# A change to a kernel

A Trainium2 kernel in raw Bass for eight cores. Each change is traced through the code before it is run; then its result is given, and at the end why.

## The inputs

From the reference program:

~~~python
D_MODEL = 1024
BATCH = 16
SEQ = 256
DEPTH = 1
DEC_BATCH = 8
DEC_SEQ = 1024
GRID_W = 64
CHUNK = 64
EPS = 1e-6
N_MOD = 9
D_FF = 2816
GLA_HEADS = 4
GLA_DK = 128
GLA_DV = 256
GLA_LOWRANK = 16
GLA_TAU = 16.0
GLA_QK = GLA_HEADS * GLA_DK
GLA_V = GLA_HEADS * GLA_DV
SSD_HEADS = 16
SSD_HEAD_DIM = 64
SSD_GROUPS = 2
SSD_STATE = 128
SSD_INNER = SSD_HEADS * SSD_HEAD_DIM
SSD_BC = SSD_GROUPS * SSD_STATE
SSD_CONV_DIM = SSD_INNER + 2 * SSD_BC
CONV_K = 3
D_MIX = GLA_V + SSD_INNER
IN_SIZES = (GLA_QK, GLA_QK, GLA_V, GLA_V, GLA_LOWRANK, GLA_LOWRANK,
            SSD_INNER, SSD_CONV_DIM, SSD_HEADS, SSD_HEADS)
N_IN = sum(IN_SIZES)
def setup_inputs(seed: int = 0) -> dict:
    key = jax.random.key(seed)
    ks = jax.random.split(key, 32)
    f32 = jnp.float32
    nrm = lambda k, shape, scale: jax.random.normal(k, shape, f32) * scale
    dt0 = jnp.exp(jax.random.uniform(ks[20], (DEPTH, 2, SSD_HEADS), f32,
                                     math.log(1e-3), math.log(1e-1)))
    return {
        'x_prompt': nrm(ks[0], (BATCH, SEQ, D_MODEL), 1.0),
        'x_sample': nrm(ks[1], (DEC_BATCH, DEC_SEQ, D_MODEL), 1.0),
        'state_gla': nrm(ks[2], (DEC_BATCH, DEPTH, 2, GLA_HEADS, GLA_DK, GLA_DV), 1.0),
        'state_ssd': nrm(ks[3], (DEC_BATCH, DEPTH, 2, SSD_HEADS, SSD_HEAD_DIM, SSD_STATE), 0.1),
        'c': nrm(ks[4], (DEC_BATCH, D_MODEL), 1.0),
        'c_ctx': nrm(ks[5], (D_MODEL,), 1.0),
        'norm_ffn1': 1.0 + nrm(ks[6], (DEPTH, D_MODEL), 0.02),
        'norm_mix': 1.0 + nrm(ks[7], (DEPTH, D_MODEL), 0.02),
        'norm_ffn2': 1.0 + nrm(ks[8], (DEPTH, D_MODEL), 0.02),
        'w_mod': nrm(ks[9], (DEPTH, D_MODEL, N_MOD * D_MODEL), 0.5 * D_MODEL ** -0.5),
        'b_mod': nrm(ks[10], (DEPTH, N_MOD * D_MODEL), 0.02),
        'ffn1_w_in': nrm(ks[11], (DEPTH, D_MODEL, 2 * D_FF), D_MODEL ** -0.5),
        'ffn1_w_out': nrm(ks[12], (DEPTH, D_FF, D_MODEL), D_FF ** -0.5),
        'ffn2_w_in': nrm(ks[13], (DEPTH, D_MODEL, 2 * D_FF), D_MODEL ** -0.5),
        'ffn2_w_out': nrm(ks[14], (DEPTH, D_FF, D_MODEL), D_FF ** -0.5),
        'w_in': nrm(ks[15], (DEPTH, D_MODEL, N_IN), D_MODEL ** -0.5),
        'gla_w_a2': nrm(ks[16], (DEPTH, 2, GLA_LOWRANK, GLA_QK), GLA_LOWRANK ** -0.5),
        'gla_b_a': nrm(ks[17], (DEPTH, 2, GLA_QK), 0.1),
        'gla_norm_w': 1.0 + nrm(ks[18], (DEPTH, GLA_DV), 0.02),
        'conv_w': nrm(ks[19], (DEPTH, CONV_K, CONV_K, SSD_CONV_DIM), 1.0 / CONV_K),
        'conv_b': nrm(ks[21], (DEPTH, SSD_CONV_DIM), 0.02),
        'dt_bias': dt0 + jnp.log(-jnp.expm1(-dt0)),
        'a_log': jnp.log(jax.random.uniform(ks[22], (DEPTH, 2, SSD_HEADS), f32, 1.0, 16.0)),
        'd_skip': 1.0 + nrm(ks[23], (DEPTH, SSD_HEADS), 0.1),
        'ssd_norm_w': 1.0 + nrm(ks[24], (DEPTH, SSD_INNER), 0.02),
        'w_out': nrm(ks[25], (DEPTH, D_MIX, D_MODEL), D_MIX ** -0.5),
        'final_norm': 1.0 + nrm(ks[26], (D_MODEL,), 0.02),
    }
~~~

## The kernel

This version passes the check below. Parts that the changes do not touch are left out, as marked.

~~~python
import contextlib
import numpy as np
import concourse.bass as bass
import concourse.mybir as mybir
from concourse.bass_utils import run_bass_kernel_spmd
F32 = mybir.dt.float32
BF16 = mybir.dt.bfloat16
AF = mybir.ActivationFunctionType
ALU = mybir.AluOpType
D = 1024
TOK = 1536
NCH = 12
# ... lines 13 to 15 left out
SB_BYTES = 206 * 1024
def _esize(dt):
    return 2 if dt == BF16 else 4
class Signals:
# ... lines 20 to 30 left out
    def inc(self, name, *key):
        return self._up(1, name, key)
    def dma(self, name, *key):
        return self._up(16, name, key)
    def at(self, name, *key):
        value = self.table[(name,) + key] if self.table else 1
        return self._sem(name), value
# ... lines 38 to 45 left out
    def take(self, b, kind, *key):
        before = self.last.get(b)
        self.last[b] = (kind,) + key
        self.noted[(kind,) + key] = b
        if before is None:
            return []
        name = self.freed[before[0]]
        sem, value = self.sig.at(name, *before[1:])
        if self.known.get(name, 0) >= value:
            return []
        self.known[name] = value
        return [(sem, value)]
    def ap(self, b):
        return self.ps[:, b * 512:(b + 1) * 512]
    def of(self, kind, *key):
        return self.ap(self.table[(kind,) + key] if self.table else 0)
class Room:
    def __init__(self, sb, base, size):
        self.sb, self.base, self.size, self.off = sb, base, size, 0
    def take(self, nelem, dt, align=512):
        self.off = (self.off + align - 1) // align * align
        o = self.base + self.off
        self.off += nelem * _esize(dt)
        assert self.off <= self.size, (self.off, self.size)
        return view(self.sb, o, nelem, dt)
def view(sb, off, nelem, dt):
    a = sb[:, off // 4:(off + nelem * _esize(dt)) // 4]
    return a if dt == F32 else a.bitcast(dt)
# ... lines 74 to 92 left out
def program(table):
    nc = bass.Bass("TRN2", target_bir_lowering=False)
    def din(name, shape):
        return nc.dram_tensor(name, list(shape), F32, kind="ExternalInput").ap()
    def dout(name, shape):
        return nc.dram_tensor(name, list(shape), F32, kind="ExternalOutput").ap()
# ... lines 99 to 115 left out
    dsk = din("d_skip", [1, 16])
# ... lines 117 to 122 left out
    with contextlib.ExitStack() as es:
        sb = es.enter_context(nc.sbuf_tensor("SB", [128, SB_BYTES // 4], F32))
        ps = es.enter_context(nc.psum_tensor("PS", [128, 4096], F32))
        sig = Signals(nc, es, table.get("signals", {}))
        at, inc, dma = sig.at, sig.inc, sig.dma
        banks = Banks(ps, sig, table.get("banks", {}), {
            "rt": "cols", "mod": "modT", "x0": "xT0", "x1": "xT1", "ss": "rs_ln", "g": "sgt", "u": "actT", "o": "xres",
# ... lines 130 to 136 stand in the diff
        hT = A.take(8 * TOK, BF16).rearrange("p (k t) -> p k t", k=8)
        cst = A.take(NCONST * 128, F32)
        cstb = A.take(NCONST * 128, BF16)
        identF = cst[:, 0:128]
        onesF = cst[:, 7 * 128:8 * 128]
        identB, triFb, triBb, onesB = (cstb[:, i * 128:(i + 1) * 128] for i in (0, 2, 4, 7))
# ... lines 143 to 158 left out
        o_stage = (A.off + 511) // 512 * 512
        stage = [A.take(1024, F32) for _ in range(2)]
        sq8 = view(sb, o_stage, 8 * 512, BF16).rearrange("p (k t) -> p k t", k=8)
        arena0 = (A.off + 511) // 512 * 512
# ... lines 163 to 169 stand in the diff
        actT = FA.take(22 * TOK, BF16).rearrange("p (j t) -> p j t", j=22)
        FA.off = 0
# ... lines 172 to 181 left out
            def take(self, key, until):
                i = self.turn % NSLOT
                self.turn += 1
                before, self.until[i] = self.until[i], until
                self.noted[key] = i
                return i, ([at(*before)] if before else [])
            def of(self, key, k, ncol):
                i = self.past[key] if self.past else 0
                return view(sb, slot_off[i], k * ncol, BF16).rearrange("p (k c) -> p k c", k=k)
# ... lines 191 to 193 left out
        MA = Room(sb, arena0, ARENA - BC_BYTES)
        negm = [cstb[:, (9 + d) * 128:(10 + d) * 128].unsqueeze(1).to_broadcast([128, 4, 128]) for d in range(2)]
        snw_bc = bcT[:, 0:1024]
# ... lines 197 to 202 stand in the diff
        D2b = [cstb[:, 640:768], cstb[:, 768:896]]
        tri2b = cstb[:, 1024:1152]
        ENDS = [slice(REF, 128, 127 - REF), slice(0, REF + 1, REF)]
        class Mix:
            def __init__(self, w, T0, NT, seqs, v, is2d):
# ... lines 208 to 216 left out
                MM = Room(sb, o_mm, 20480) if is2d else Room(sb, arena0 + ARENA - BC_BYTES - 20480, 20480)
# ... lines 218 to 235 left out
                o_front = MA.off
# ... lines 237 to 283 left out
                self.T_scr = [MM.take(512, BF16).rearrange("p (h t) -> p h t", h=4) for _ in range(2)]
                self.T_xw = [[MM.take(512, BF16) for _ in range(2)] for _ in seqs]
                if not is2d:
                    self.ssacc = MM.take(2 * NCK, F32, 256)
# ... lines 288 to 300 stand in the diff
                self.sst = MA.take(NCK, F32, 256)
                self.rsd = MA.take(NCK, F32, 256)
                self.T_yn = [MA.take(512, BF16) for _ in range(2)]
                if is2d:
# ... lines 305 to 334 left out
            def xc(self, j):
# ... lines 336 to 346 left out
            def scan_chunk(self, si, d, i):
                cs = self.seqs[si][0]
                return cs[i] if d == 0 else cs[-1 - i]
            def zs(self, g, c):
                own = self.NCK // 2
                if c >= own:
                    if self.is2d:
                        return hT[:, 2 * (c - own):2 * (c - own) + 2, 0:512].bitcast(F32)
                    z = self.z_own[:, 512 * (c - own):512 * (c - own + 1)]
                elif c > 0:
                    z = self.yz[g][:, 2 * c:2 * c + 2, :].rearrange("p c f -> p (c f)").bitcast(F32)
                else:
                    z = cst[:, 640:1152]
                return z.rearrange("p (j f) -> p j f", j=2)
# ... lines 361 to 364 left out
            def first(self, d, c):
                return any(init == "zero" and c == (cs[0] if d == 0 else cs[-1]) for cs, init, _ in self.seqs)
            def steps(self, i):
                for si, (cs, init, oidx) in enumerate(self.seqs):
                    for d in range(2):
# ... lines 370 to 375 stand in the diff
               Mix(1, 512, 1024, [(list(range(8)), "load", None)], 1, True)]
        v3 = lambda a: a.rearrange("p (h q) -> p h q", h=8)
        bc3 = lambda a: a.unsqueeze(2).to_broadcast([128, 8, 64])
        f128 = lambda a: a.rearrange("p (c f) -> p c f", f=128)
        f256 = lambda a: a.rearrange("p (c f) -> p c f", f=256)
        f8 = lambda a: a.rearrange("p (c h) -> p c h", h=8)
# ... lines 382 to 390 left out
        def pe_prog(e):
            def begin(kind, *key, bank=None):
                b = banks.next() if bank is None else bank
                for w in banks.take(b, kind, *key):
                    e.wait_ge(*w)
                return banks.ap(b)
            def acc(out, pairs):
                last = len(pairs) - 1
                for i, (lhsT, rhs) in enumerate(pairs):
                    ins = e.matmul(out, lhsT, rhs, start=(i == 0), stop=(i == last))
                return ins
# ... lines 402 to 494 left out
            def begin_front(kind, *key):
                return begin(kind, *key, bank=3 + banks.next(5))
# ... lines 497 to 574 left out
            def ssd_project(M, g, tiles):
                for j, tl in tiles:
                    if tl == 0 and j in (0, 4):
                        e.wait_ge(*slots.landed(("X" if j == 0 else "BC", M.w, g)))
# ... lines 579 to 587 stand in the diff
                    e.wait_ge(*at("diag", w, g, j))
                    for tl in range(NTL):
                        bk = begin("cv", w, g, j, tl)
                        acc(M.rows(bk), [(M.diag[j % 2][:, ti, :], M.pad_at(j, tl, ky - 1, kx - 1))
                                         for ti, (ky, kx) in enumerate(M.taps)]).then_inc(*inc("f_cv", w, g, j, tl))
                e.wait_ge(*slots.landed(("Z", w, g)))
                sZ = slots.of(("Z", w, g), 8, 512)
                for c in range(NCK):
                    bz = begin("bz", w, g, c)
                    acc(bz, [(hT[:, k, M.chunk(c)], sZ[:, k, :]) for k in range(8)]).then_inc(*inc("f_bz", w, g, c))
                    if c % 4 == 0:
                        e.wait_ge(*at("xc", w, g, 5, c // 4))
# ... lines 600 to 603 left out
                for c4 in range(NCK // 4):
                    bt = begin("bt", w, g, c4).bitcast(BF16)
                    for cc in range(4):
                        c = c4 * 4 + cc
# ... lines 608 to 636 stand in the diff
                    return (2, 3, 7)[misc[0] % 3]
                def st_A(u):
                    c, d, half = u
                    c0 = d * 16 + 8 * g + 4 * half
                    bb = begin("bb", w, g, u, bank=M.units.index(u) % 2)
                    e.matmul(bb.rearrange("p (h t) -> p h t", h=4), identB, negm[d], start=True, stop=False)
                    for h4 in range(4):
# ... lines 644 to 646 left out
                        ins = e.matmul(o_, M.dtal[:, c, c0 + h4:c0 + h4 + 1].to_broadcast([128, 128]), TRIb[d],
                                       start=False, stop=(h4 == 3))
# ... lines 649 to 684 stand in the diff
                    for h4 in range(4):
                        hh = half * 4 + h4
# ... lines 687 to 692 stand in the diff
            def ssd_out(M):
# ... lines 694 to 736 left out
            for M in MIX:
# ... lines 738 to 743 stand in the diff
                        if h < 4:
# ... lines 745 to 757 left out
        def act_prog(e):
# ... lines 759 to 815 left out
            def gla_back(M, h, s):
# ... lines 817 to 830 left out
                for c2 in M.po_s.get(s - 1, ()):
# ... lines 832 to 839 left out
                    e.activation(sq[:, 4:6], sq[:, 2:4], AF.Exp, scale=-0.5).then_inc(*inc("grstd", w, h, c2))
# ... lines 841 to 845 left out
            def ssd_pad(M, g, tiles):
                for j, tl in tiles:
                    if (j, tl) == (0, 0):
# ... lines 849 to 857 stand in the diff
                    for tl in range(NTL):
                        e.wait_ge(*at("f_cv", w, g, j, tl))
                        e.activation(M.xc(j)[:, tl * 512:(tl + 1) * 512], banks.of("cv", w, g, j, tl), AF.Silu,
                                     bias=colsB[:, 108 + ci:109 + ci]).then_inc(*inc("xc", w, g, j, tl))
                for c in range(NCK):
                    e.wait_ge(*at("f_bz", w, g, c))
                    e.activation(M.zs(g, c), f256(banks.of("bz", w, g, c)), AF.Silu).then_inc(*inc("zs", w, g, c))
                    if c % 2 == 1:
# ... lines 866 to 878 stand in the diff
                def exps(ui, u):
                    c, d, half = u
                    e.wait_ge(*at("f_bb", w, g, u))
                    if ui >= 2:
                        e.wait_ge(*at("scr", w, g, M.units[ui - 2]))
                    for h4 in range(4):
                        hh = half * 4 + h4
                        ins = e.activation(M.T_eL[ui % 2][:, h4, :], banks.of("bb", w, g, u)[:, h4 * 128:(h4 + 1) * 128],
                                           AF.Exp, bias=M.SM[:, d, 0, c, hh:hh + 1])
# ... lines 888 to 900 stand in the diff
                    if ui < M.nstep:
                        store_states(ui)
                    for c in M.at_slot(ui, 4):
                        e.wait_ge(*at("yz", w, g, c))
# ... lines 905 to 933 left out
            for M in MIX:
                w = M.w
                e.wait_ge(*at("dt_raw", w))
                e.activation(M.dt, M.dt, AF.Exp).then_inc(*inc("dt_e", w))
                e.wait_ge(*at("dt_e", w))
                e.activation(M.dt, M.dt, AF.Ln, bias=1.0).then_inc(*inc("dt", w))
# ... lines 940 to 945 stand in the diff
                        if h < 4:
# ... lines 947 to 985 left out
        def dve_prog(e):
# ... lines 987 to 1061 left out
            def gla_front(M, h, s):
# ... lines 1063 to 1076 left out
                for d, c4 in M.d1_s.get(s - 1, ()):
                    n = 2 * c4 + d
                    Eq, Ek, cs = M.T_Eq[n % 2], M.T_Ek[n % 2], slice(c4 * 4, c4 * 4 + 4)
# ... lines 1080 to 1100 left out
                for c4 in M.kt_s.get(s - 1, ()):
                    cs = slice(c4 * 4, c4 * 4 + 4)
# ... lines 1103 to 1113 left out
            def gla_back(M, h, s):
                w, b = M.w, h % 2
                for i in M.chain_s.get(s, ()):
                    for si, d, c, on in M.steps(i):
                        if not on:
                            continue
                        S = M.Sg[si][d]
# ... lines 1121 to 1152 left out
            def ssd_diag(M, g, j):
                ci, nt = M.conv_channel(g, j), len(M.taps)
                o = (M.taps[0][0] * 3 + M.taps[0][1]) * 12 + ci
                if j >= 2:
                    e.wait_ge(*at("f_cv", M.w, g, j - 2, M.NTL - 1))
# ... lines 1158 to 1166 stand in the diff
                    ssd_diag(M, g, 1)
                for j in range(2, 6):
                    ssd_diag(M, g, j)
                for c in range(0, NCK, 2):
                    e.wait_ge(*at("f_xt0", w, g, c))
                    e.tensor_copy(M.x_tok[:, c, :], banks.of("xt0", w, g, c).bitcast(BF16)[:, 0:512]) \
                        .then_inc(*inc("xtok0", w, g, c))
                for c4 in range(NCK // 4):
# ... lines 1175 to 1198 stand in the diff
                            if i > 0:
                                e.wait_ge(*at("f_rec", w, g, si, d, i - 1))
                            e.tensor_tensor(v3(M.T_xw[si][d]), v3(M.x_tok[:, c, :]), bc3(M.SM[:, d, 2, c, :]), ALU.mult) \
                                .then_inc(*inc("xw", w, g, si, d, i))
# ... lines 1203 to 1240 stand in the diff
                weighted_x(0)
                for ui in range(len(M.units) + 4):
                    if ui < len(M.units):
                        u = M.units[ui]
                        c, d, half = u
                        if ui % 16 == 0:
                            e.wait_ge(*at("CB", w, g, c // 4))
                        e.wait_ge(*at("eL", w, g, u))
                        if ui >= 2:
                            e.wait_ge(*at("f_scr", w, g, M.units[ui - 2]))
                        e.tensor_tensor(M.T_scr[ui % 2], M.T_eL[ui % 2], M.CB[:, c, :].unsqueeze(1).to_broadcast([128, 4, 128]),
                                        ALU.mult).then_inc(*inc("scr", w, g, u))
                    if ui + 1 < M.nstep and len(M.seqs) == 1:
                        weighted_x(ui + 1)
                    if ui < M.nstep:
# ... lines 1256 to 1263 stand in the diff
                        gated(c)
            def ssd_out(M):
                w, NCK = M.w, M.NCK
                e.wait_ge(*at("ssq", w, 1, NCK - 1))
                e.tensor_tensor(M.sst, M.ssacc[:, 0:NCK], M.ssacc[:, NCK:2 * NCK], ALU.add).then_inc(*inc("sst", w))
# ... lines 1269 to 1294 left out
                                  banks.of("x0", c).rearrange("p (k t) -> p k t", k=4)).then_inc(*inc("xT0", c))
            for n, (lo, hi) in enumerate(((0, 256), (256, 768), (768, 1280), (1280, 1360))):
# ... lines 1297 to 1302 stand in the diff
            x_tile(2)
            e.wait_ge(*at("aexp"))
            e.tensor_scalar(a_bc, a_bc, -1.0, None, ALU.mult).then_inc(*inc("a_bc"))
# ... lines 1306 to 1313 left out
            for M in MIX:
# ... lines 1315 to 1326 left out
                e.tensor_tensor(M.dt, banks.of("dtp", w)[:, 0:NCK * 32].rearrange("p (c h) -> p c h", h=32), c32(dtb_bc),
                                ALU.add).then_inc(*inc("dt_raw", w))
                e.wait_ge(*at("dt", w))
                e.tensor_tensor(M.dta, M.dt, c32(a_bc), ALU.mult).then_inc(*inc("dta", w))
                e.wait_ge(*at("dta", w))
                e.tensor_copy(M.dtah, M.dta).then_inc(*inc("dtah", w))
                e.wait_ge(*at("dtah", w))
                e.tensor_tensor(M.dtal, M.dta, M.dtah, ALU.subtract).then_inc(*inc("dtal", w))
                e.wait_ge(*at("dtal", w))
# ... lines 1336 to 1341 stand in the diff
                            gla_back(M, h - 1, s)
# ... lines 1343 to 1354 left out
        def pool_prog(e):
            def load(key, k, pieces, until):
# ... lines 1357 to 1369 left out
            def ffn(i):
# ... lines 1371 to 1376 left out
                for m in range(8):
# ... lines 1378 to 1406 stand in the diff
                    load(("wo", M.w, part, blk), nk, [w_out[row0:row0 + nk * 128, blk * ncol:(blk + 1) * ncol]],
# ... lines 1408 to 1422 left out
            for M in MIX:
# ... lines 1424 to 1444 left out
                for g in range(2):
# ... lines 1446 to 1454 stand in the diff
            e.dma_start(out=rtA[0:120, :], in_=rt[0:120, :]).then_inc(*dma("consts", 1))
            e.dma_start(out=rtB[0:120, :], in_=rt[120:240, :]).then_inc(*dma("consts", 2))
            for n, (lo, src) in enumerate(((0, gnw), (256, snw), (1280, dsk), (1296, dtb), (1328, alog))):
                e.dma_start(out=rowtab[0:1, lo:lo + src.shape[1]], in_=src).then_inc(*dma("rows", n))
            for c in range(NCH):
                e.dma_start(out=xst[c], in_=xin[c * 128:(c + 1) * 128, :]).then_inc(*dma("x%d" % (c // 4), c))
            for M in MIX:
                w = M.w
                for h in range(4):
                    for si, (cs, init, oidx) in enumerate(M.seqs):
                        for d in range(2):
                            if init == "load":
                                e.wait_ge(*(at("Sgst", w, h - 1, si, 1, M.nstep - 1) if h else at("yz", 0, 1, 0)))
                                e.dma_start(out=M.Sg[si][d], in_=sg_in[d, h]).then_inc(*dma("sg_ld%d" % d, w, h))
                    for si, (cs, init, oidx) in enumerate(M.seqs):
                        for d in range(2):
                            if oidx is not None:
                                e.wait_ge(*at("Sfin", w, h, si, d))
                                e.dma_start(out=nsg_out[oidx, d, h], in_=M.Sg[si][d]).then_inc(*dma("nsg", w, h, si, d))
                for g in range(2):
# ... lines 1475 to 1492 stand in the diff
                e.dma_start(out=y_out[c * 128:(c + 1) * 128, :], in_=stage[c % 2]).then_inc(*dma("y%d" % (c % 2), c))
            e.wait_ge(*at("nsg", 0, 3, 1, 1))
            e.wait_ge(*at("nss", 0, 1, 1, 1, 3))
# ... lines 1496 to 1504 left out
def build():
    _, table = program({})
    nc, _ = program(table)
# ... lines 1508 to 1547 left out
def kernel(**inputs):
# ... lines 1549 to 1556 left out
    nsg = np.zeros((16, 1, 2, 4, 128, 256), np.float32)
    nss = np.zeros((16, 1, 2, 16, 64, 128), np.float32)
# ... lines 1559 to 1566 left out
~~~

## The check

Each version is built for the chip and then run in the instruction-level simulator with its race detector on. The run must end, and the outputs must be finite and agree with the reference within bounds. A version can fail by a data race, a semaphore race, a deadlock, NaN or inf, wrong values, a read of memory that it has not written, or a refusal by the build. The simulator fills memory that was never written with NaN and refuses most reads of bytes that still belong to an earlier tile.

## Change 1, to the kernel above

~~~diff
--- before.py
+++ after.py
@@ -130,7 +130,7 @@
             "row": "bcT", "af": "afT", "dtp": "dt_raw", "q": "qT", "k": "kT", "kt": "kit", "vr": "rs",
             "gate": "gate_e", "d1": "Ek", "cF": "cF", "cB": "comb", "kv": "Sg", "po": "og",
             "ot": "oT", "xc": "pad", "cv": "xc", "xt0": "xtok0", "xt1": "xtok1", "bt": "btok", "cum": "cumS", "cb": "CB",
-            "sin": "Sinit", "rec": "Srec", "sout": "stg", "bb": "eL", "yin": "yadd", "byf": "t1", "byb": "t2",
+            "rec": "Srec", "str": "Sst", "bb": "eL", "yin": "yadd", "byf": "t1", "byb": "t2",
             "bz": "zs", "yt0": "yT0", "yt1": "yT1", "yo0": "yst0", "yo1": "yst1"})
         A = Room(sb, 0, SB_BYTES)
         xT = A.take(8 * TOK, F32).rearrange("p (k t) -> p k t", k=8)
@@ -163,7 +163,7 @@
         ARENA = SB_BYTES - arena0
         BC_BYTES = 9 * 512
         FA = Room(sb, arena0, ARENA - BC_BYTES)
-        bcT = view(sb, arena0 + ARENA - BC_BYTES, 1104, F32)
+        bcT = view(sb, arena0 + ARENA - BC_BYTES, 1124, F32)
         rowtab = hT[:, 6:8, :].bitcast(F32).rearrange("p k t -> p (k t)")[:, 0:1360]
         wa2 = cst[:, 128:384].bitcast(BF16)
         gnw_bc = cst[:, 1152:1408]
@@ -197,6 +197,9 @@
         dsk_bc = bcT[:, 1024:1040]
         dtb_bc = bcT[:, 1040:1072]
         a_bc = bcT[:, 1072:1104]
+        dskF = bcT[:, 1104:1112]
+        dskH = bcT[:, 1112:1116].bitcast(BF16)
+        dskL = bcT[:, 1116:1124]
         REF = 64
         D1b = [cstb[:, 128:256], cstb[:, 384:512]]
         TRIb = [cstb[:, 256:384], cstb[:, 512:640]]
@@ -288,13 +291,12 @@
                 MA.off = o_set[0]
                 self.Sstore = [c3(512) for _ in range(2)]
                 assert MA.off <= o_set[1]
-                MA.off = o_front if is2d else o_front + 8 * 1024
+                MA.off = o_front + 8 * 1024
                 self.CB = c3(128, F32)
-                self.T_t1 = [MA.take(512, F32) for _ in range(2)]
-                self.T_t2 = [MA.take(512, F32) for _ in range(2)]
-                self.T_xd = (MM if is2d else MA).take(512, F32)
-                self.T_stg = [[view(sb, o_stage + (2 * si + d) * 2048, 512, F32) for d in range(2)] for si in range(len(seqs))]
-                self.T_sin = [self.T_t1[0], self.T_t1[1]]
+                self.T_t1 = MA.take(512, F32)
+                spare = MM if is2d else MA
+                self.T_t2 = spare.take(512, F32)
+                self.dskD = spare.take(2 * 4 * 128, BF16).rearrange("p (n j f) -> p n j f", n=2, j=4)
                 MA.off = o_set[0]
                 self.yT = MA.take(8 * NT, BF16).rearrange("p (j t) -> p j t", j=8)
                 MA.off = o_set[1]
@@ -370,6 +372,8 @@
                         yield si, d, self.scan_chunk(si, d, i), init == "zero" or i < len(cs) - 1
             def out_slot(self, c):
                 return max(4 * c + 3, self.nstep - 1 + 2 * c)
+            def carried(self, c):
+                return [d for d in (1, 0) if not self.first(d, c)]
             def at_slot(self, ui, after):
                 return [c for c in range(self.NCK) if self.out_slot(c) + after == ui]
         MIX = [Mix(0, 0, 512, [([0, 1], "zero", 0), ([2, 3], "zero", 1)], 0, False),
@@ -579,9 +583,18 @@
                     bk = begin_front("xc", M.w, g, j, tl)
                     wj = M.ssd_weights(g, j)
                     acc(bk, [(wj[:, k, :], hT[:, k, M.tok(tl)]) for k in range(8)]).then_inc(*inc("f_xc", M.w, g, j, tl))
+            def ssd_cum(M, g):
+                n8 = M.NCK * 8
+                for d in range(2):
+                    cl = slice(d * 16 + 8 * g, d * 16 + 8 * g + 8)
+                    bk = begin_front("cum", M.w, g, d)
+                    for k_, L_ in enumerate((TRIb[d], D2b[d], onesB)):
+                        ins = acc(f8(bk[:, k_ * n8:(k_ + 1) * n8]), [(L_, M.dtah[:, :, cl]), (L_, M.dtal[:, :, cl])])
+                    ins.then_inc(*inc("f_cum", M.w, g, d))
             def ssd(M, g):
                 w, NCK, NTL = M.w, M.NCK, M.NTL
                 if g > 0:
+                    ssd_cum(M, g)
                     ssd_project(M, g, [(j, tl) for j in range(6) for tl in range(NTL)])
                 for j in range(6):
                     e.wait_ge(*at("pad", w, g, j, NTL - 1))
@@ -608,29 +621,12 @@
                         ins = e.transpose(bt[:, cc * 128:(cc + 1) * 128], M.xcBC[:, 0, c * 128:(c + 1) * 128], identB)
                     ins.then_inc(*inc("f_bt", w, g, c4))
                 BT, CT = M.xcBC[:, 0, :], M.xcBC[:, 1, :]
-                n8 = NCK * 8
-                for d in range(2):
-                    cl = slice(d * 16 + 8 * g, d * 16 + 8 * g + 8)
-                    bk = begin("cum", w, g, d)
-                    if g == 0 and d == 0:
-                        e.wait_ge(*at("dtal", w))
-                    for k_, L_ in enumerate((TRIb[d], D2b[d], onesB)):
-                        ins = acc(f8(bk[:, k_ * n8:(k_ + 1) * n8]), [(L_, M.dtah[:, :, cl]), (L_, M.dtal[:, :, cl])])
-                    ins.then_inc(*inc("f_cum", w, g, d))
                 for c4 in range(NCK // 4):
                     bk = begin("cb", w, g, c4)
                     for cc in range(4):
                         o = slice((c4 * 4 + cc) * 128, (c4 * 4 + cc + 1) * 128)
                         ins = e.matmul(bk[:, cc * 128:(cc + 1) * 128], BT[:, o], CT[:, o], start=True, stop=True)
                     ins.then_inc(*inc("f_cb", w, g, c4))
-                for si, (cs, init, oidx) in enumerate(M.seqs):
-                    for d in range(2):
-                        if init == "load":
-                            e.wait_ge(*at("ss_ld%d" % d, w, g))
-                            bk = begin("sin", w, g, si, d)
-                            for q in range(4):
-                                ins = e.transpose(bk[:, q * 128:(q + 1) * 128], M.T_sin[d][:, q * 128:(q + 1) * 128], identF)
-                            ins.then_inc(*inc("f_sin", w, g, si, d))
                 misc = [0]
                 def next_misc():
                     misc[0] += 1
@@ -649,36 +645,41 @@
                     ins.then_inc(*inc("f_bb", w, g, u))
                 def from_states(c):
                     gc = slice(c * 128, (c + 1) * 128)
-                    for d, kind in ((1, "byb"), (0, "byf")):
+                    for d in M.carried(c):
+                        kind = ("byf", "byb")[d]
                         e.wait_ge(*at("Sst", w, g, d, c))
                         e.matmul(begin(kind, w, g, c, bank=next_misc()), CT[:, gc], M.Sstore[d][:, c, :],
                                  start=True, stop=True).then_inc(*inc("f_" + kind, w, g, c))
+                def states_across(i):
+                    for si, d, c, on in M.steps(i):
+                        if i > 0:
+                            e.wait_ge(*at("Srec", w, g, si, d, i - 1))
+                        elif M.seqs[si][1] == "load":
+                            e.wait_ge(*at("ss_ld%d" % d, w, g))
+                        else:
+                            continue
+                        bk = begin("str", w, g, d, c, bank=next_misc())
+                        for q in range(4):
+                            ins = e.transpose(bk[:, q * 128:(q + 1) * 128], M.Ss[si][d][:, q * 128:(q + 1) * 128], identF)
+                        ins.then_inc(*inc("f_str", w, g, d, c))
                 def recur(i):
                     for si, d, c, on in M.steps(i):
                         if on:
                             e.wait_ge(*at("xw", w, g, si, d, i))
-                            e.matmul(begin("rec", w, g, si, d, i, bank=next_misc()), M.B_tok[:, c, :], M.T_xw[si][d],
-                                     start=True, stop=True).then_inc(*inc("f_rec", w, g, si, d, i))
-                def states_out():
-                    for si, (cs, init, oidx) in enumerate(M.seqs):
-                        for d in range(2):
-                            if oidx is not None:
-                                e.wait_ge(*at("Srec", w, g, si, d, M.nstep - 1))
-                                bk = begin("sout", w, g, si, d, bank=next_misc())
-                                for q in range(4):
-                                    ins = e.transpose(bk[:, q * 128:(q + 1) * 128], M.Ss[si][d][:, q * 128:(q + 1) * 128],
-                                                      identF)
-                                ins.then_inc(*inc("f_sout", w, g, si, d))
+                            bk = begin("rec", w, g, si, d, i, bank=next_misc())
+                            for q in range(4):
+                                ins = e.matmul(bk[:, q * 128:(q + 1) * 128], M.T_xw[si][d][:, q * 128:(q + 1) * 128],
+                                               M.B_tok[:, c, :], start=True, stop=True)
+                            ins.then_inc(*inc("f_rec", w, g, si, d, i))
                 st_A(M.units[0])
                 st_A(M.units[1])
                 for ui, u in enumerate(M.units):
                     c, d, half = u
                     if ui < M.nstep:
+                        states_across(ui)
                         recur(ui)
                     if ui + 2 < len(M.units):
                         st_A(M.units[ui + 2])
-                    if ui == 5:
-                        states_out()
                     if ui % 4 == 0:
                         yin = begin("yin", w, g, c, bank=4 + c % 3)
                     e.wait_ge(*at("scr", w, g, u))
@@ -687,6 +688,13 @@
                         ins = e.matmul(yin[:, hh * 64:(hh + 1) * 64], M.T_scr[ui % 2][:, h4, :],
                                        M.x_tok[:, c, hh * 64:(hh + 1) * 64],
                                        start=(d == 0 and hh == 0), stop=(d == 1 and hh == 7))
+                    if (d, half) == (0, 1):
+                        if c == 0:
+                            e.wait_ge(*at("dskD", w, g))
+                        for j in range(4):
+                            for n in range(2):
+                                ins = e.matmul(yin[:, j * 128:(j + 1) * 128], M.xcX[:, j, c * 128:(c + 1) * 128],
+                                               M.dskD[:, n, j, :], start=False, stop=False)
                     ins.then_inc(*inc("f_scr", w, g, u))
                     for c_ in M.at_slot(ui, 0):
                         from_states(c_)
@@ -738,6 +746,8 @@
                 e.wait_ge(*at("hT", 1, 0 if M.w == 0 else 2, 7))
                 mixer_front(M)
                 for h in range(5):
+                    if h == 4:
+                        ssd_cum(M, 0)
                     for s in range(M.NS):
                         if h > 0:
                             gla_back(M, h - 1, s)
@@ -849,9 +859,21 @@
                         e.wait_ge(*at("pad0", M.w, g))
                     e.wait_ge(*at("f_xc", M.w, g, j, tl))
                     e.copy(M.pad_at(j, tl), M.rows(banks.of("xc", M.w, g, j, tl))).then_inc(*inc("pad", M.w, g, j, tl))
+            def ssd_cum(M, g):
+                n8 = M.NCK * 8
+                for d in range(2):
+                    bk = banks.of("cum", M.w, g, d)
+                    e.wait_ge(*at("ncum", M.w, g, d))
+                    e.activation(M.SM[:, d, 1], f8(bk[:, 0:n8]), AF.Exp)
+                    e.activation(M.SM[:, d, 2], f8(bk[:, n8:2 * n8]), AF.Exp).then_inc(*inc("wend", M.w, g, d))
+                    for r in range(2):
+                        ins = e.activation(M.SM[64 * r:64 * r + 64, d, 3, :, 0:4],
+                                           f8(bk[64 * r:64 * r + 64, 2 * n8:3 * n8])[:, :, r:8:2], AF.Exp)
+                    ins.then_inc(*inc("cumS", M.w, g, d))
             def ssd(M, g):
                 w, NCK, NTL = M.w, M.NCK, M.NTL
                 if g > 0:
+                    ssd_cum(M, g)
                     ssd_pad(M, g, [(j, tl) for j in range(6) for tl in range(NTL)])
                 for j in range(6):
                     ci = M.conv_channel(g, j)
@@ -866,13 +888,6 @@
                         e.wait_ge(*at("f_xt1", w, g, c))
                         e.copy(M.x_tok[:, c, :], banks.of("xt1", w, g, c).bitcast(BF16)[:, 0:512]) \
                             .then_inc(*inc("xtok1", w, g, c))
-                n8 = NCK * 8
-                for d in range(2):
-                    bk = banks.of("cum", w, g, d)
-                    e.wait_ge(*at("ncum", w, g, d))
-                    e.activation(M.SM[:, d, 1], f8(bk[:, 0:n8]), AF.Exp)
-                    e.activation(M.SM[:, d, 2], f8(bk[:, n8:2 * n8]), AF.Exp).then_inc(*inc("wend", w, g, d))
-                    e.activation(M.SM[:, d, 3], f8(bk[:, 2 * n8:3 * n8]), AF.Exp).then_inc(*inc("cumS", w, g, d))
                 for c4 in range(NCK // 4):
                     e.wait_ge(*at("f_cb", w, g, c4))
                     e.copy(M.CB[:, c4 * 4:c4 * 4 + 4, :], f128(banks.of("cb", w, g, c4))).then_inc(*inc("CB", w, g, c4))
@@ -888,13 +903,9 @@
                     ins.then_inc(*inc("eL", w, g, u))
                 def store_states(i):
                     for si, d, c, on in M.steps(i):
-                        if i > 0:
-                            e.wait_ge(*at("Srec", w, g, si, d, i - 1))
-                        elif M.seqs[si][1] == "zero":
-                            e.wait_ge(*at("Szero", w, g, si, d))
-                        else:
-                            e.wait_ge(*at("Sinit", w, g, si, d))
-                        e.copy(M.Sstore[d][:, c, :], M.Ss[si][d]).then_inc(*inc("Sst", w, g, d, c))
+                        if i > 0 or M.seqs[si][1] == "load":
+                            e.wait_ge(*at("f_str", w, g, d, c))
+                            e.copy(M.Sstore[d][:, c, :], banks.of("str", w, g, d, c)).then_inc(*inc("Sst", w, g, d, c))
                 for ui in range(len(M.units) + 4):
                     if ui < len(M.units):
                         exps(ui, M.units[ui])
@@ -940,6 +951,8 @@
                 e.wait_ge(*at("dtmax", w))
                 e.activation(M.dta, M.dta, AF.Ln).then_inc(*inc("lndt", w))
                 for h in range(5):
+                    if h == 4:
+                        ssd_cum(M, 0)
                     for s in range(M.NS + 1):
                         if h > 0:
                             gla_back(M, h - 1, s)
@@ -1158,9 +1171,20 @@
                 e.tensor_tensor(M.diag[j % 2][:, 0:nt, :], identB.unsqueeze(1).to_broadcast([128, nt, 128]),
                                 colsB[:, o:o + (nt - 1) * 12 + 1:12].unsqueeze(2).to_broadcast([128, nt, 128]), ALU.mult) \
                     .then_inc(*inc("diag", M.w, g, j))
+            def ssd_cum(M, g):
+                n8 = M.NCK * 8
+                for d in range(2):
+                    cl = slice(d * 16 + 8 * g, d * 16 + 8 * g + 8)
+                    e.wait_ge(*at("f_cum", M.w, g, d))
+                    e.wait_ge(*at("lndt", M.w))
+                    e.scalar_tensor_tensor(M.SM[:, d, 0], f8(banks.of("cum", M.w, g, d)[:, 0:n8]), -1.0, M.dta[:, :, cl],
+                                           ALU.mult, ALU.add).then_inc(*inc("ncum", M.w, g, d))
+                    e.wait_ge(*at("wend", M.w, g, d))
+                    e.tensor_tensor(M.SM[:, d, 2], M.SM[:, d, 2], M.dt[:, :, cl], ALU.mult).then_inc(*inc("wdt", M.w, g, d))
             def ssd(M, g):
                 w, NCK, NTL = M.w, M.NCK, M.NTL
                 if g > 0:
+                    ssd_cum(M, g)
                     e.wait_ge(*at("ssq", w, g - 1, NCK - 1))
                     ssd_border(M, g)
                     ssd_diag(M, g, 0)
@@ -1175,24 +1199,17 @@
                     e.wait_ge(*at("f_bt", w, g, c4))
                     e.tensor_copy(M.B_tok[:, c4 * 4:c4 * 4 + 4, :],
                                   f128(banks.of("bt", w, g, c4).bitcast(BF16)[:, 0:512])).then_inc(*inc("btok", w, g, c4))
-                n8 = NCK * 8
-                for d in range(2):
-                    cl = slice(d * 16 + 8 * g, d * 16 + 8 * g + 8)
-                    e.wait_ge(*at("f_cum", w, g, d))
-                    e.wait_ge(*at("lndt", w))
-                    e.scalar_tensor_tensor(M.SM[:, d, 0], f8(banks.of("cum", w, g, d)[:, 0:n8]), -1.0, M.dta[:, :, cl],
-                                           ALU.mult, ALU.add).then_inc(*inc("ncum", w, g, d))
-                    e.wait_ge(*at("wend", w, g, d))
-                    if not M.is2d and g == d == 0:
-                        e.wait_ge(*at("nsg", w, 3, len(M.seqs) - 1, 1))
-                    e.tensor_tensor(M.SM[:, d, 2], M.SM[:, d, 2], M.dt[:, :, cl], ALU.mult).then_inc(*inc("wdt", w, g, d))
+                e.tensor_tensor(M.dskD[:, 0], identB.unsqueeze(1).to_broadcast([128, 4, 128]),
+                                dskH[:, 4 * g:4 * g + 4].unsqueeze(2).to_broadcast([128, 4, 128]), ALU.mult)
+                e.tensor_tensor(M.dskD[:, 1], identB.unsqueeze(1).to_broadcast([128, 4, 128]),
+                                dskL[:, 4 * g:4 * g + 4].unsqueeze(2).to_broadcast([128, 4, 128]), ALU.mult) \
+                    .then_inc(*inc("dskD", w, g))
                 for si, (cs, init, oidx) in enumerate(M.seqs):
                     for d in range(2):
                         if init == "zero":
+                            if g > 0:
+                                e.wait_ge(*at("nss", w, g - 1, len(M.seqs) - 1, 1, 3))
                             e.memset(M.Ss[si][d], 0.0).then_inc(*inc("Szero", w, g, si, d))
-                        else:
-                            e.wait_ge(*at("f_sin", w, g, si, d))
-                            e.tensor_copy(M.Ss[si][d], banks.of("sin", w, g, si, d)).then_inc(*inc("Sinit", w, g, si, d))
                 def weighted_x(i):
                     for si, d, c, on in M.steps(i):
                         if on:
@@ -1203,38 +1220,36 @@
                 def recur(i):
                     for si, d, c, on in M.steps(i):
                         if on:
-                            S = M.Ss[si][d]
-                            e.wait_ge(*at("Sdec", w, g, si, d, i))
+                            if M.first(d, c):
+                                e.wait_ge(*at("Szero", w, g, si, d))
+                            else:
+                                e.wait_ge(*at("f_str", w, g, d, c))
                             e.wait_ge(*at("f_rec", w, g, si, d, i))
-                            e.tensor_tensor(S, S, banks.of("rec", w, g, si, d, i), ALU.add) \
-                                .then_inc(*inc("Srec", w, g, si, d, i))
-                def states_out():
-                    for si, (cs, init, oidx) in enumerate(M.seqs):
-                        for d in range(2):
-                            if oidx is not None:
-                                e.wait_ge(*at("f_sout", w, g, si, d))
-                                if g > 0:
-                                    e.wait_ge(*at("nss", w, g - 1, len(M.seqs) - 1, 1, 3))
-                                e.tensor_copy(M.T_stg[si][d], banks.of("sout", w, g, si, d)).then_inc(*inc("stg", w, g, si, d))
+                            for q in range(4):
+                                S = M.Ss[si][d][:, q * 128:(q + 1) * 128]
+                                ins = e.scalar_tensor_tensor(S, S, M.SM[:, d, 3, c, q:q + 1],
+                                                             banks.of("rec", w, g, si, d, i)[:, q * 128:(q + 1) * 128],
+                                                             ALU.mult, ALU.add)
+                            ins.then_inc(*inc("Srec", w, g, si, d, i))
                 def combine(c):
-                    t1, t2 = M.T_t1[c % 2], M.T_t2[c % 2]
-                    e.wait_ge(*at("f_byb", w, g, c))
-                    e.tensor_tensor(v3(t2), v3(banks.of("byb", w, g, c)), bc3(M.SM[:, 1, 1, c, :]), ALU.mult) \
-                        .then_inc(*inc("t2", w, g, c))
-                    e.wait_ge(*at("f_byf", w, g, c))
-                    e.tensor_tensor(v3(t1), v3(banks.of("byf", w, g, c)), bc3(M.SM[:, 0, 1, c, :]), ALU.mult) \
-                        .then_inc(*inc("t1", w, g, c))
-                    e.wait_ge(*at("t1", w, g, c))
+                    for d in M.carried(c):
+                        out, kind = ((M.T_t1, "byf"), (M.T_t2, "byb"))[d]
+                        if c > 0:
+                            e.wait_ge(*at("yz", w, g, c - 1))
+                        e.wait_ge(*at("f_" + kind, w, g, c))
+                        e.tensor_tensor(v3(out), v3(banks.of(kind, w, g, c)), bc3(M.SM[:, d, 1, c, :]), ALU.mult) \
+                            .then_inc(*inc(("t1", "t2")[d], w, g, c))
+                    e.wait_ge(*at(("t1", "t2")[d], w, g, c))
                     e.wait_ge(*at("f_scr", w, g, (c, 1, 1)))
-                    e.tensor_tensor(t1, t1, banks.of("yin", w, g, c), ALU.add).then_inc(*inc("yadd", w, g, c))
+                    e.tensor_tensor(out, out, banks.of("yin", w, g, c), ALU.add).then_inc(*inc("yadd", w, g, c))
                 def gated(c):
-                    t1, t2 = M.T_t1[c % 2], M.T_t2[c % 2]
+                    t = (M.T_t1, M.T_t2)[M.carried(c)[-1]]
                     e.wait_ge(*at("yadd", w, g, c))
-                    e.wait_ge(*at("t2xd", w, g, c))
-                    e.tensor_tensor(t1, t1, t2, ALU.add).then_inc(*inc("tsum", w, g, c))
-                    e.wait_ge(*at("tsum", w, g, c))
+                    if len(M.carried(c)) > 1:
+                        e.tensor_tensor(t, t, M.T_t2, ALU.add).then_inc(*inc("tsum", w, g, c))
+                        e.wait_ge(*at("tsum", w, g, c))
                     e.wait_ge(*at("zs", w, g, c))
-                    e.tensor_tensor(f256(M.yz[g][:, c, :]), f256(t1), M.zs(g, c), ALU.mult).then_inc(*inc("yz", w, g, c))
+                    e.tensor_tensor(f256(M.yz[g][:, c, :]), f256(t), M.zs(g, c), ALU.mult).then_inc(*inc("yz", w, g, c))
                 e.wait_ge(*at("wdt", w, g, 1))
                 e.wait_ge(*at("cumS", w, g, 1))
                 e.wait_ge(*at("xtok1", w, g, NCK - 1))
@@ -1256,8 +1271,6 @@
                         recur(ui)
                     if ui + 1 < M.nstep and len(M.seqs) > 1:
                         weighted_x(ui + 1)
-                    if ui == 6:
-                        states_out()
                     for c in M.at_slot(ui, 1):
                         combine(c)
                     for c in M.at_slot(ui, 2):
@@ -1297,6 +1310,14 @@
                 e.wait_ge(*at("f_row", n))
                 dst = gnw_bc if n == 0 else bcT[:, lo - 256:hi - 256]
                 e.tensor_copy(dst, banks.of("row", n)[:, 0:hi - lo]).then_inc(*inc("bcT", n))
+            e.wait_ge(*at("bcT", 3))
+            for r in range(2):
+                ins = e.tensor_copy(dskF[64 * r:64 * r + 64, :], dsk_bc[64 * r:64 * r + 64, r:16:2])
+            ins.then_inc(*inc("dsk", 0))
+            e.wait_ge(*at("dsk", 0))
+            e.tensor_copy(dskH, dskF).then_inc(*inc("dsk", 1))
+            e.wait_ge(*at("dsk", 1))
+            e.tensor_tensor(dskL, dskF, dskH, ALU.subtract).then_inc(*inc("dsk", 2))
             x_tile(0)
             x_tile(1)
             mod_add(0)
@@ -1336,6 +1357,7 @@
                 e.tensor_scalar(M.dta, M.dt, 1e-19, None, ALU.max).then_inc(*inc("dtmax", w))
                 for h in range(5):
                     if h == 4:
+                        ssd_cum(M, 0)
                         ssd_border(M, 0)
                     for s in range(M.NS + 1):
                         if h > 0:
@@ -1378,29 +1400,6 @@
                     load(("out", i, m), 22, [wo[:, m * 128:(m + 1) * 128]], ("f_o", i, m, 2))
                     if mod_after_out(i, m):
                         mod(mod_after_out(i, m))
-            def ssd(M, g):
-                w, NCK = M.w, M.NCK
-                e.wait_ge(*at("wdt", w, g, 1))
-                e.wait_ge(*at("cumS", w, g, 1))
-                e.wait_ge(*at("xtok1", w, g, NCK - 1))
-                for ui in range(len(M.units) + 4):
-                    if ui < M.nstep:
-                        for si, d, c, on in M.steps(ui):
-                            if on:
-                                S = M.Ss[si][d]
-                                e.wait_ge(*at("Sst", w, g, d, c))
-                                e.tensor_tensor(v3(S), v3(S), bc3(M.SM[:, d, 3, c, :]), ALU.mult) \
-                                    .then_inc(*inc("Sdec", w, g, si, d, ui))
-                    for c in M.at_slot(ui, 0):
-                        if c > 0:
-                            e.wait_ge(*at("t2xd", w, g, c - 1))
-                        e.tensor_tensor(v3(M.T_xd), v3(M.x_tok[:, c, :]), bc3(dsk_bc[:, 8 * g:8 * g + 8]), ALU.mult) \
-                            .then_inc(*inc("xd", w, g, c))
-                    for c in M.at_slot(ui, 1):
-                        t2 = M.T_t2[c % 2]
-                        e.wait_ge(*at("xd", w, g, c))
-                        e.wait_ge(*at("t2", w, g, c))
-                        e.tensor_tensor(t2, t2, M.T_xd, ALU.add).then_inc(*inc("t2xd", w, g, c))
             def wout(M, part, row0, nk):
                 ncol = 512 if nk > 2 else 1024
                 for blk in range(1024 // ncol):
@@ -1446,9 +1445,7 @@
                     if g == 1:
                         ssd_loads(1)
                     load(("Z", w, g), 8, [w_in[:, 3104 + g * 512:3104 + (g + 1) * 512]], ("f_bz", w, g, NCK - 1))
-                ssd(M, 0)
                 wout(M, 4, 1024, 8)
-                ssd(M, 1)
             ffn(2)
         def sp_prog(e):
             e.dma_start(out=cst, in_=consts_d).then_inc(*dma("consts", 0))
@@ -1475,18 +1472,18 @@
                     for si, (cs, init, oidx) in enumerate(M.seqs):
                         for d in range(2):
                             if init == "load":
-                                e.wait_ge(*at("f_cb", w, g, M.NCK // 4 - 1))
+                                e.wait_ge(*(at("f_str", w, g - 1, d, M.scan_chunk(si, d, M.nstep - 1)) if g else at("xc", w, 0, 0, 0)))
                                 for q in range(4):
-                                    e.dma_start(out=M.T_sin[d][:, q * 128:(q + 1) * 128],
+                                    e.dma_start(out=M.Ss[si][d][:, q * 128:(q + 1) * 128],
                                                 in_=ss_in[d, 8 * g + 2 * q:8 * g + 2 * q + 2].rearrange("h p n -> (h p) n")) \
                                         .then_inc(*dma("ss_ld%d" % d, w, g))
                     for si, (cs, init, oidx) in enumerate(M.seqs):
                         for d in range(2):
                             if oidx is not None:
-                                e.wait_ge(*at("stg", w, g, si, d))
+                                e.wait_ge(*at("Srec", w, g, si, d, M.nstep - 1))
                                 for q in range(4):
                                     e.dma_start(out=nss_out[oidx, d, 8 * g + 2 * q:8 * g + 2 * q + 2].rearrange("h p n -> (h p) n"),
-                                                in_=M.T_stg[si][d][:, q * 128:(q + 1) * 128]).then_inc(*dma("nss", w, g, si, d, q))
+                                                in_=M.Ss[si][d][:, q * 128:(q + 1) * 128]).then_inc(*dma("nss", w, g, si, d, q))
             for c in range(NCH):
                 e.wait_ge(*at("yst0", c))
                 e.wait_ge(*at("yst1", c))
~~~

### Trace

1. The diff, in order.
- Bank table: "sin" and "sout" go; "str" is added, freed by "Sst".
- bcT: 1104 to 1124 columns, holding dskF, dskH and dskL.
- Mix: CB starts at `o_front + 8 * 1024` for both mixes, T_t1 and T_t2 become single, dskD is new, T_stg, T_sin and T_xd go. `carried` is new.
- PE: `ssd_cum` moves earlier, states are transposed per step ("str"), "rec" makes four matmuls, yin takes the D skip.
- ACT: `ssd_cum` moves, SM slot 3 is written per partition half, Sstore is copied from PSUM.
- DVE: `ssd_cum` loses the `nsg` wait; dskD, Szero, recur, combine, gated and the dsk tables change.
- Pool: `ssd` goes.
- SP: ss_in lands in Ss, and nss is sent from Ss.

2. Does bcT still fit? 1124 × 4 = 4496 bytes, and BC_BYTES is 4608. It fits. dskH takes columns 1112 to 1115, 16 bytes, eight bf16. dsk_bc at 1024:1040 comes from row n=3, and `at("bcT", 3)` precedes the read. dskF[64r.., q] = dsk[2q+r], and channel tile j of group g holds heads 8g+2j and 8g+2j+1, so `4 * g:4 * g + 4` selects correctly.

3. Do the D-skip matmuls accumulate properly? For chunk c the unit (0,0) starts at hh=0 and clears the bank's bits; heads 1 to 7 then overwrite their own clear columns. The skip follows (0,1), when all 512 columns are set, so it adds. The Trainium skill's PSUM page states this rule of clear and set bits. dskD[:,0] carries the high part and dskD[:,1] the low. PE waits `dskD` at c=0. At g=1 DVE rewrites dskD after combine has waited f_scr for every chunk of g=0. Closed.

4. Is the state layout consistent? rec: lhsT is T_xw [tok, 128 channels], rhs is B_tok [tok, 128], so the output is [channel, n] for head pair q. SM slot 3 on half r takes heads r, 2+r, 4+r, 6+r, so column q is head 2q+r. ss_in and nss_out use "(h p) n", which matches. The DVE update has S in SBUF, a [P,1] scalar and one PSUM operand, which is legal.

5. Does the recurrence order hold? M1: step 0 waits ss_ld and transposes; DVE waits f_str before updating S; step 1 waits Srec(0). Step 7 is not on, yet it is transposed and stored. M0: step 0 is `first`, uses Szero, and has no str; step 1 has str and on. `carried(0)` = [1] and `carried(1)` = [0], and Sst exists for each. All names are produced.

6. Can single T_t1 and T_t2 be overwritten early? M1 slots begin 7, 9, 11, 15: combine(0) at 8, gated(0) at 9, combine(1) at 10. M0 slots are 3, 7, 11, 15. The `yz` wait on c-1 is already issued in program order. It holds.

7. PE lost `at("dtal", w)`. By h=4 PE must have waited on results of the DVE made for heads 0 to 3, and these follow dtal in the DVE queue, so dtal is covered. For the "cum" bank, ACT waits ncum, so the DVE read precedes the ACT reads, and cumS frees it. At g=1 f_cum follows g=0's last f_scr, so SM is no longer being read by exps.

8. Which waits went with the removed blocks? DVE used to run `e.wait_ge(*at("nsg", w, 3, len(M.seqs) - 1, 1))` for M0, before wdt. That put DVE, and everything behind it, after the DMA that reads M0's Sg for head 3. Nothing in the diff replaces it. SP issues that DMA, then waits Srec(0,0,...) and issues nss. DVE at g=1 waits `nss` of g=0, a different DMA. The Trainium skill's DMA page says completion is not FIFO per issuing engine, and this wait comes only at g=1, so at g=0 nothing printed shows that nsg has read Sg.

9. Who can write those bytes next? In M0 the Szero memset and T_xw follow with no nsg wait. In M1 the Sg load waits only `at("yz", 0, 1, 0)`. That was transitively behind nsg through the DVE wait; that wait is now gone. Both mixes take from the one Room MA. The lines that place Sg and Ss are left out, so the exact overlay is not shown.

10. Does the same question arise for nss? Formerly the output DMA read T_stg in o_stage. Now it reads `M.Ss[si][d][:, q * 128:(q + 1) * 128]` in place. Group 0 is closed by the `nss` wait before the memset at g=1. Group 1 of M0 has no printed wait before SP's last lines, `at("nss", 0, 1, 1, 1, 3)`. M1's writes in the arena may start once the engines have finished M0, while those reads may still be pending. Ss was only an on-chip buffer before, so M1 had no earlier reason to wait for it.

11. Is the g=1 load into M1's Ss safe? It waits f_str of the last step, which follows Srec(6), and nothing updates Ss after that. The first load waits xc(1,0,0,0). The earlier owner of those bytes is not shown.

12. Space: in M1, MM trades T_xd (2048) for T_t2 and dskD (4096), a growth of 2048 bytes. The rest of MM is left out, so no total can be formed. M0's run shrinks from 12288 to 8192 bytes, which could explain the dropped nsg wait if Sg lay under the old tail. It would not order M1's writes.

13. Weighing: the arithmetic, banks and recurrence close. The exposed accesses are two outgoing DMA reads, nsg(0,3) and nss(0,1), whose source tiles have lost or never gained a printed wait before the arena is reused. A hidden wait or a lucky placement could close both. The forecast is an unordered DMA read against a later write, with a pass close behind.

Verdict before the run: it fails with a data race (chance of passing: 45 in 100).

### Result

The version failed with a data race.

~~~text
RaceCondition: Single-core race (core 0)
READ(SB) without proper synchronization with prior op WRITE(SB) which is DVE instruction #374, but this READ is only synchronized with DVE instructions through #373.
Prior Instruction I-14012 : DVE TensorCopy out=[dt.bfloat16@SB_set+75264:[[105472, 128], [1, 512]]] in=[dt.bfloat16@PS_set+3072:[[8192, 128], [1, 512]]]  update:S[s_xtok0]++1
Current Instruction I-14026 : DVE TensorTensor out=[dt.bfloat16@SB_set+100608:[[105472, 128], [1, 512]]] in=[dt.bfloat16@SB_set+75264:[[105472, 128], [1, 512]], dt.float32@SB_set+48576:[[52736, 128], [1, 8], [0, 64]]] op=AluOpType.mult  update:S[s_xw]++1
~~~

## Trying a fix

The prior instruction is the DVE `tensor_copy` that increments `xtok0`; the current one is the DVE multiply in `weighted_x` that increments `xw`. Both lines name the `x_tok` bytes at 75264. Counted through M0's `ssd`, the twelve instructions between I-14012 and the third `xw` multiply put I-14026 at si=1, d=0, c=2, and I-14012 at the copy for c=2, the last even chunk. DVE queue order alone does not make the write visible. Before the change `wdt` was incremented after these copies, so waiting for it covered them. Moving `ssd_cum` ahead of them left `wdt` older, and `xtok1` counts ACT's odd chunks only. The reader needs the last `xtok0` increment. A wait beside `wdt` keeps the early `ssd_cum` and serves both mixes and groups. PE's readers of `x_tok` and `B_tok` wait for later DVE increments, `scr` and `xw`.

~~~diff
--- before.py
+++ after.py
@@ -1253,4 +1253,5 @@
                 e.wait_ge(*at("wdt", w, g, 1))
                 e.wait_ge(*at("cumS", w, g, 1))
+                e.wait_ge(*at("xtok0", w, g, NCK - 2))
                 e.wait_ge(*at("xtok1", w, g, NCK - 1))
                 weighted_x(0)
~~~

NCK is 4 or 8, so NCK - 2 names the last even copy, and its count covers the earlier ones. The increment precedes the wait in DVE's own queue, so no deadlock and no memory are added. The Ss memsets and first T_xw writes were reached without a report. What remains is the dropped `nsg` wait and the in-place `nss` reads before M1 reuses the arena, whose placement is not printed; that is the main doubt. Chance of passing: 72 in 100.

The patched version passed the check.

The run confirms that the added wait closes the reported race and that no other one is reported; the patched version was not run on a chip. It cures the fault and keeps the early `ssd_cum`. It holds DVE until its last even copy has landed. "the twelve instructions between I-14012 and the third `xw` multiply" is false: thirteen numbers lie between, I-14013 to I-14025. The placing "at si=1, d=0, c=2" does not follow either: counted from the copy for c=0, the wait and copy for c=2 and the eleven waits and operations after them also make thirteen, and I-14026 is then the first `xw` multiply. The other operand points there: SM slot 2 lies 64 floats past the start of SM, and 48576 - 64 is 48512, a 512-byte boundary, which leaves c=0. So I-14012 is most likely the copy for c=0, no `T_xw` write had been reached before the report, and the added wait covers both even copies. The offset 75264 counts bf16 elements, as the row step 105472 shows, so the byte offset is 150528. The `nsg` and `nss` doubt rested on left-out placement.

## Why change 1 failed

The rule, from the message and the Trainium skill's VectorE page: queue order does not make a same-engine read-after-write safe. Before the change, the `wdt` wait ahead of `weighted_x(0)` was met by an instruction younger than the even copies, and so ordered them without naming them. The added wait truly orders the read.

On a chip, that page's measured stale reads vanished with one intervening DVE op; here the `btok` copy, two `dskD` products and `Szero` memsets intervene, so likely only the checker objects (not run).

The trace in hindsight. The outcome was forecast rightly but from a wrong cause. Steps 8 to 10 decided it, on DMA reads of Sg and Ss whose placement and surrounding waits are left out. Step 8 listed only the lost `nsg` wait and missed that the retained `wdt` wait stopped covering `xtok0`. Step 13 is false in "The exposed accesses are two outgoing DMA reads": the reported pair is a DVE copy and a DVE read of `M.x_tok`. The patched version keeps the same `nsg` and `nss` lines and passed, so neither suspicion is a race the check reports. Step 7 rested on left-out gate lines for `dtal`. The recounts in steps 2, 6 and 12 stand: 4496 bytes, slots 7, 9, 11, 15, and 12288 to 8192.

To carry over. When a block that increments a semaphore is moved earlier on its engine, list each later wait on it, on any engine, and check which reads and writes between the new and old places it used to cover.
